# A change to a kernel

A Trainium2 kernel in raw Bass. Each change is traced through the code before it is run; then its result is given, and at the end why.

## The inputs

From the reference program:

~~~python
D_MODEL = 1024
BATCH = 1
SEQ = 256
DEPTH = 2
GRID_W = 64
CTX_LEN = 256
N_MIXERS = 2
GLA_HEADS = 4
GLA_DK = D_MODEL // 2
GLA_DV = D_MODEL
GLA_DK_HEAD = GLA_DK // GLA_HEADS
GLA_DV_HEAD = GLA_DV // GLA_HEADS
GLA_LOW_RANK = 16
GLA_GATE_NORM = 16.0
GLA_CHUNK = 64
ROPE_BASE = 10000.0
NA_HEADS = 16
NA_HEAD_DIM = D_MODEL // NA_HEADS
NA_KH = 8
NA_KW = 16
D_FF = 2816
CONV_W = 3
EPS = 1e-6
DEPTH_2 = 1
N_META = 16
D_MIX = D_MODEL
D_HYENA = D_MIX // 2
D_HGRN = D_MIX - D_HYENA
HYENA_ORDER = 2
SHORT_CONV = 3
FILTER_EMB = 33
FILTER_BANDS = (FILTER_EMB - 1) // 2
FILTER_HIDDEN = 64
DECAY_TARGET = 1e-2
FAST_DECAY_PCT = 0.3
SLOW_DECAY_PCT = 1.5
HGRN_HEAD_DIM = 128
HGRN_HEADS = D_HGRN // HGRN_HEAD_DIM
CHUNK = 64
N_GROUPS = 8
EXPERTS_PER_GROUP = 8
N_EXPERTS = N_GROUPS * EXPERTS_PER_GROUP
TOP_K = 2
D_EXPERT = D_MODEL // 2
MOE_BLOCK = 128
D_HYENA_PROJ = (HYENA_ORDER + 1) * D_HYENA
D_HGRN_PROJ = 5 * D_HGRN
D_IN_PROJ = D_HYENA_PROJ + D_HGRN_PROJ
def setup_inputs(seed=0):
    out = dict(first_inputs(seed))
    for name, value in second_inputs(seed + 1).items():
        if name != "x":
            out[name + "_2"] = value
    return out
def setup_inputs(seed=0):
    import zlib
    import numpy as np
    out = dict(_drawn_inputs(seed))
    spreads = {}
    factors = {'norm1_g': 3.395,
     'norm2_g': 3.411,
     'ffn_conv_b': 3.646,
     'gla_a_b': 3.18,
     'gla_norm_g': 5.121,
     'na_rpb': 7.567,
     'conv_b_2': 2.674,
     'filt_freq_2': 6.135,
     'hyena_norm_2': 5.34,
     'lb_fwd_2': 8.0,
     'lb_bwd_2': 8.0,
     'hgrn_norm_2': 6.954,
     'norm_mix_2': 3.166,
     'norm_ffn_2': 4.088,
     'norm_final_2': 5.642}
    for name, (base, spread) in spreads.items():
        noise = np.random.default_rng([zlib.crc32(name.encode()), seed]).standard_normal(out[name].shape)
        drawn = base * np.exp(spread * noise) if base else spread * noise
        out[name] = __import__('jax').numpy.asarray(drawn.astype(out[name].dtype))
    for name, factor in factors.items():
        out[name] = (out[name] * factor).astype(out[name].dtype)
    return out
~~~

## The kernel

This version passes the check below. Parts that the changes do not touch are left out, as marked.

~~~python
from contextlib import ExitStack
import numpy as np
import concourse.bass as bass
from concourse import mybir
F32 = mybir.dt.float32
F32R = mybir.dt.float32r
I32 = mybir.dt.int32
U32 = mybir.dt.uint32
ALU = mybir.AluOpType
ACT = mybir.ActivationFunctionType
AX_X = mybir.AxisListType.X
P = 128
D = 1024
DC = D // P
NT = 256
TT = 512
D_FF = 2816
FC = D_FF // P
# ... lines 19 to 22 left out
N_META = 16
T2 = N_META + NT
NFFT = 2 * T2
NF = T2 + 1
HY = 512
# ... lines 28 to 43 left out
LOG_EXP = "natural_log_exp_and_others"
# ... lines 45 to 67 left out
    def add(kind, layer, index, kc, w, free, slot, after=None):
# ... lines 69 to 98 left out
def build(nc, d, out):
    ctx = ExitStack()
    with ctx:
        def sb(name, shape, dt=F32):
            return ctx.enter_context(nc.sbuf_tensor("s_" + name, shape, dt))
# ... lines 104 to 111 left out
        S = Sems()
        pb = [ctx.enter_context(nc.psum_tensor(f"bank{i}", [P, 512], F32)) for i in range(8)]
        NRING = 4
        ring, ring_r = zip(*[sb_both(f"ring{k}", [P, 4096]) for k in range(NRING)])
        xT, xT_r = sb_both("xT", [P, DC, TT])
        hT, hT_r = sb_both("hT", [P, DC, TT])
        sq = sb("sq", [P, 2, TT])
        rstd = sb("rstd", [P, TT])
        cols = sb("cols", [P, NCOL])
        ka = sb("ka", [P, KA_N])
# ... lines 122 to 127 stand in the diff
        arena, arena_r = sb_both("arena", [P, AW])
        def carve(start=0, tensor=None, limit=None):
            at = [start]
            flat = arena if tensor is None else tensor
            def take(*shape):
# ... lines 133 to 143 left out
        def col(name, i, n=1, rows=P):
            o = COL[name][0] + i
            return cols[0:rows, o:o + n]
# ... lines 147 to 153 stand in the diff
        g_S_at = t.at[0]
        g_S = t(2, 8, 256)
        kg, g_low, g_aw2 = t(KG_N), t(TT), t(512)
        g_tm, g_tg_at = t(2, TT), t.at[0]
        g_tg, g_tb, g_e2, g_e3, g_dm, g_dk = t(2, TT), t(2, TT), t(2, TT), t(4, TT), t(2, TT), t(2, TT)
        g_e5, g_att, g_n = t(4, 8), t(2, 4 * P), t(8)
        ada_sc, g_aw1_at = t(DC, 32), t.at[0]
# ... lines 161 to 180 left out
        f_hi_rest = carve(f_at - 4 * TT, tensor=arena_r)(FC - DC, TT)
        W_HALF, W_OUT = DC * 256, FC * P
        w_at = AW - 3 * W_HALF
        assert f_at + DC * TT <= w_at and f_at - 4 * TT + (FC - DC) * TT <= w_at - 320
        w_hi = [arena_r[:, w_at + W_HALF * k:w_at + W_HALF * (k + 1)].rearrange("p (c a n) -> p c a n", a=2, n=P) for k in range(3)]
# ... lines 186 to 192 stand in the diff
        IN2_DONE = [("hy_mm", 2 * k + 2) for k in range(6)] + [("hg_mm", 2 * k + 2) for k in range(6)] \
            + [("hg_v_mm", 3), ("hg_v_mm", 6), ("hg_v_mm", 8), ("hg_v_mm", 10)]
        def f_hi(c, T):
            return hT_r[:, c, 0:T] if c < DC else f_hi_rest[:, c - DC, 0:T]
# ... lines 197 to 199 left out
        n_q, n_k, n_v, n_o = t(DC, NT), t(DC, TT), t(4, D), t(DC, NT)
        n_bias, n_s, n_pt = t(4, TT), t(3, TT), t(2, TT)
# ... lines 202 to 211 stand in the diff
        q_q, q_k, q_lf, q_g, q_v = t(HEADS, T2), t(2 * HEADS, T2), t(2 * HEADS, T2), t(2, HY), t(3, HY)
        q_scan, q_mask, lbv, q_n = t(2 * T2), t(2, P), t(16), t(16)
        q_at = t.at[0]
# ... lines 215 to 221 stand in the diff
        assert t0.at[0] <= DC * T2
        f_a, f_h, f_z, f_w12, f_k = t(T2), t(T2), t(T2), t(2, HID), t(T2)
        assert t.at[0] <= w_at
        t.at[0] = w_at
        q_set.append((t(2, T2), t(2, T2), t(2, NT), t(2, NT), t(2, NT), t(2, NT)))
# ... lines 227 to 232 stand in the diff
        r_lg, r_t1, r_t2 = t(2, NG + NE), t(2, NE), t(2, NE)
        r_sm, r_oh, r_M = t(20, 2), t(6, 16), t(3, 2, NE)
# ... lines 235 to 245 left out
        slot_at = [t.at[0], t.at[0] + 4096]
# ... lines 247 to 253 left out
        for n, (_, _, _, kc, w, f, s, after) in enumerate(slabs):
# ... lines 255 to 271 left out
        spec_slab, out2_slab = FIRST["in2"] + 6, FIRST["out2"]
        spec_ring, out2_ring = [slot_of[spec_slab + i] for i in range(2)], [slot_of[out2_slab + i] for i in range(2)]
# ... lines 274 to 281 stand in the diff
        e_in = [(f"slab_in{e_ring[i]}", count[e_ring[i]]) if i in e_ring else (f"expert_in{i}", 0) for i in range(NSLOT)]
        sems = S
        block = ctx.enter_context(nc.Block())
        G_SCALE = 1.0 / GATE_NORM
        g_scan = kg[:, KG["scan"][0]:KG["scan"][0] + TT]
        G_ORDER = [[4, 5, 6, 7, 0, 1, 2, 3], [7, 6, 5, 4, 3, 2, 1, 0]]
        def g_u(i, c):
# ... lines 289 to 299 stand in the diff
        seen = [0, 0]
        def two(h, dr):
            return 2 * (h % 2) + dr
        def norm_plan(name, chunks):
            norms[name] = (seen[0], seen[1])
# ... lines 305 to 311 stand in the diff
        def _(sp):
            sp.dma_start(xT[:, :, :], d["xT"].rearrange("p (c t) -> p c t", t=TT)).then_inc(S["xT_in"], 16)
# ... lines 314 to 321 left out
            def load(n):
# ... lines 323 to 328 left out
                sp.dma_start(e_slot[n % NSLOT], weights[n % 3][n // 3, :, :]).then_inc(S[e_in[n % NSLOT][0]], 16)
            for n in range(3 * GE * MIDDLE):
                load(n)
            sp.wait_ge(S["tables"], 1)
            table = r_tab.bitcast(I32)
            n_extra = sp.value_load(table[0:1, EXTRA:EXTRA + 1], min_val=0, max_val=EXTRA)
            with sp.Fori(0, EXTRA) as j:
                with sp.If(j < n_extra):
# ... lines 337 to 340 left out
                    for part in range(3):
                        v = weights[part][bass.ds(e, 1), :, :].rearrange("o p n -> p (o n)")
                        sp.dma_start(e_slot[part], v).then_inc(S["x_in"], 16)
# ... lines 344 to 347 left out
            sp.dma_start(out[0:P, :], r_h2[:, 0, :]).then_inc(S["stored"], 16)
# ... lines 349 to 358 stand in the diff
                for i, (x, y) in enumerate(((g_e3[:, two(h, p), :], g_qk[:, h, :]), (g_tm[:, p, :], g_qk[:, 4 + h, :]))):
# ... lines 360 to 373 stand in the diff
            pool.wait_ge(S["ffn_out_x"], 3 * DC)
            pool.dma_start(q_scan, d["k_scan2"][:, 0:2 * T2]).then_inc(S["b2_in"], 16)
            pool.dma_start(q_mask, d["k_scan2"][:, 2 * T2:2 * T2 + 2 * P].rearrange("p (a n) -> p a n", n=P)).then_inc(S["b2_in"], 16)
            pool.wait_ge(S["fin_h"], DC)
            for i, (t0, n) in enumerate(TTILE):
                pool.dma_start(w_dft[0:n, i, :], d["k_dft"][t0:t0 + n, :]).then_inc(S["dft_in"], 16)
            for i in range(6):
                f0, n = FT[i % 3]
                pool.dma_start(w_inv[0:n, i, :], d["k_idft"][(i // 3) * NF + f0:(i // 3) * NF + f0 + n, :]).then_inc(S["dft_in"], 16)
            pool.wait_ge(S["mix_h"], DC)
            pool.wait_ge(S["sq_used"], norms["hyena"][0])
            for i, (t0, n) in enumerate(TTILE):
                pool.dma_start(win[i][0:n, :], d["k_win"][t0:t0 + n, :]).then_inc(S["filt_in"], 16)
            pool.wait_ge(S["hg_v_mm"], 8)
            w3 = d["filt_w3_2"].rearrange("p (r o n) -> r p o n", r=2, n=HY)
            for r in range(2):
                pool.dma_start(fw[HID * r:HID * r + HID, :, :], w3[r]).then_inc(S["filt_in"], 16)
# ... lines 391 to 396 left out
        def _(pe):
# ... lines 398 to 400 left out
                return place[n]
# ... lines 402 to 407 stand in the diff
                    norm_chunk(name, c, chunks, bank, T, n)
# ... lines 409 to 417 left out
            def ffn(l, T, norm):
                for i in range(FC):
                    wl = halves_of(place_r[in_slab(l, i // 2)], i % 2)
                    pe.wait_ge(S["w_lo"], W_GLA + (W_FFN + W_NA) * l + i + 1)
                    for a in range(2):
                        b = (2 * i + a) % 6
                        if i >= 3:
                            pe.wait_ge(S["ffn_act" if a else "ffn_conv"], 22 * l + i - 2)
# ... lines 426 to 431 left out
                pe.wait_ge(S["ffn_act"], 22 * l + FC)
                halves = 2 if T == TT else 1
                for m in range(DC):
                    pe.wait_ge(S["w_lo"], W_GLA + (W_FFN + W_NA) * l + FC + m + 1)
                    if m >= 4:
                        pe.wait_ge(S["ffn_out_x"], 16 * l + halves * (m - 3))
                    for c in range(FC):
                        if m == 0:
                            pe.wait_ge(S["f_lo"], FC * l + c + 1)
                        last = split_mm(pb[m % 4][:, 0:T], wo_hi[m % 2][:, c, :], place_r[FIRST[f"ffn{l}_out"] + m][:, c, :], f_hi(c, T), f_lo[:, c, 0:T],
# ... lines 442 to 447 stand in the diff
                    if m >= 4:
# ... lines 449 to 454 left out
            def ada_products(g, bank, o):
                w = got(ada_slab(g))
                for c in range(DC):
                    for j in range(4):
                        last = mm(bank[32 * j:32 * j + 32, o:o + P], ada_sc[:, c, :], w[:, c, P * j:P * j + P], start=c == 0, stop=c == DC - 1,
                                  skip_group_check=True)
# ... lines 461 to 465 left out
            def ada_turn(g):
# ... lines 467 to 469 left out
                pe.transpose(pb[2 + g % 2][:, 0:P], ada_rows_sb[:, g % 2, :], ident).then_inc(S["ada_tr"], 1)
# ... lines 471 to 474 left out
            def late_turn(b):
                pe.wait_ge(S["ada_row"], ADA_EARLY + b + 1)
                k, (l, s) = ADA_BATCH[b], divmod(ADA_AT[b], ADA_N)
                mm(pb[5][:, 3 * P:3 * P + 8 * k], ident, col("ada_b2", 96 * l + 8 * s, 8 * k), start=True, stop=False, skip_group_check=True)
                for i in range(k):
# ... lines 480 to 486 stand in the diff
            for g in range(ADA_EARLY):
# ... lines 488 to 491 left out
            def rope_turn(u):
# ... lines 493 to 495 left out
                mm(pb[4 + u % 2][:, 0:NT], kg[:, 0:128], g_qk[:, u, 0:NT], start=True, stop=True).then_inc(S["rope_mm"], 1)
# ... lines 497 to 575 left out
            def scan_out(h):
# ... lines 577 to 580 left out
                for tt in range(4):
                    bank, o = pb[6 + tt // 2], 256 * (tt % 2)
                    for dr in range(2):
                        mm(bank[:, o:o + 256], g_att[:, dr, P * tt:P * tt + P], g_v[:, tt, 256 * h:256 * h + 256], start=dr == 0, stop=False,
                           skip_group_check=True)
# ... lines 586 to 621 left out
            for m in range(DC):
# ... lines 623 to 625 left out
                for k in range(6 if m < 4 else 0, DC):
                    last = mm(pb[m % 4][:, :], w[:, k, 128 * (m % 4):128 * (m % 4) + 128], g_qk[:, 4 * (k % 2) + k // 2, :], start=k == 0, stop=k == DC - 1,
                              skip_group_check=True)
# ... lines 629 to 694 left out
            project("na_out", lambda k: n_o[:, k, :], NT, 2 * DC, 1, "n2_1")
            pe.wait_ge(S["proj_x"], 3 * DC)
# ... lines 697 to 705 stand in the diff
                    wh, wl, o = w_half[k % 3], half(place_r[FIRST["in2"] + k // 2], k % 2), 128 * (u % 2)
                    pe.wait_ge(S["w_lo"], W_IN2 + k + 1)
                    if u >= 4:
                        pe.wait_ge(S[ev], ahead + u - 3)
                    elif prev:
                        pe.wait_ge(S[prev[0]], prev[1] - 3 + u)
                    for c in range(DC):
                        if slab + u == 0:
                            pe.wait_ge(S["h_lo"], 4 * DC + c + 1)
# ... lines 715 to 724 stand in the diff
            pe.wait_ge(S["hg_ev"], 12)
            for k in range(12, 16):
                wh, wl = w_half[k % 3], half(place_r[FIRST["in2"] + k // 2], k % 2)
                pe.wait_ge(S["w_lo"], W_IN2 + k + 1)
                for u, (t0, m) in enumerate(H_TILES if k < 14 else H_TILES[:2]):
# ... lines 730 to 734 left out
            def head_scores(h):
# ... lines 736 to 740 left out
                for dr in range(2):
                    for tt in range(2):
                        o, t0 = P * (2 * dr + tt), P * tt
# ... lines 744 to 754 left out
                for dr in range(2):
                    for tt in range(2):
                        o, t0 = P * (2 * dr + tt), N_META + P * tt
                        pe.transpose(pb[3][:, o:o + P], tm[:, dr, t0:t0 + P], ident)
                pe.transpose(pb[5][0:N_META, 3 * P:4 * P], tm[:, 0, 0:N_META], ident).then_inc(S["kd_tr"], 1)
# ... lines 760 to 768 left out
            def head_out(h):
# ... lines 770 to 775 left out
                for tt in range(2):
# ... lines 777 to 780 left out
                    for i, (c, dr, st) in enumerate(terms):
                        r0 = CH * (c % 2)
                        last = mm(bank[r0:r0 + CH, o:o + P], qe3[:, dr, CH * c:CH * c + CH], q_S[:, st, :], start=False, stop=i == len(terms) - 1,
                                  skip_group_check=True)
# ... lines 785 to 879 left out
            w2 = [got(FIRST["out2"] + hf) for hf in range(2)]
            TH = [(i, hf) for i in range(2) for hf in range(2)]
            def residual_and_scan(b):
# ... lines 883 to 889 stand in the diff
            residual_and_scan(0)
            norm_sum("hyena", HC, 3, T2, 512)
            for b in range(1, 4):
                if b == 3:
                    pe.wait_ge(S["rstd_ready"], norms["hyena"][1] + 1)
                residual_and_scan(b)
            pe.wait_ge(S["hyena_y"], HC)
            for b, (i, hf) in enumerate(TH):
                t0 = N_META + P * i
# ... lines 899 to 951 left out
            def combine_mm(buf, k, n):
                i, hf = TH[k]
# ... lines 954 to 1003 left out
            pe.wait_ge(S["tables"], 1)
            n_extra = pe.value_load(r_tab.bitcast(I32)[0:1, EXTRA:EXTRA + 1], min_val=0, max_val=EXTRA)
            with pe.Fori(0, EXTRA) as j:
                with pe.If(j < n_extra):
# ... lines 1008 to 1016 left out
                    gate_up(1, e_xw[:, 1, :, 0:32], [e_slot[part].rearrange("p (c n) -> p c n", n=DE) for part in range(2)]).then_inc(S["x_pe"], 1)
# ... lines 1018 to 1022 left out
                    down(1, e_slot[2].rearrange("p (c n) -> p c n", n=D)).then_inc(S["x_pe"], 1)
# ... lines 1024 to 1033 left out
        def _(act):
            table = [None]
            TABLE_OF = {ACT.Exp: LOG_EXP, ACT.Ln: LOG_EXP, ACT.Silu: ACT.Silu, ACT.Sigmoid: ACT.Sigmoid, ACT.Sin: ACT.Sin}
            def tables(name):
                if table[0] != name:
                    act.preload_act_table_set(LOG_EXP) if name == LOG_EXP else act.preload_act_table(name)
                    table[0] = name
            def A(out, in_, func, **kw):
                if func in TABLE_OF:
                    tables(TABLE_OF[func])
                return act.activation(out, in_, func, **kw)
            act.dma_start(cols[:, :], d["cols"]).then_inc(S["cols_in"], 16)
            act.dma_start(ka[:, :], d["k_a"]).then_inc(S["ka_in"], 16)
            act.dma_start(kg, d["k_g"]).then_inc(S["gla_in"], 16)
            act.dma_start(g_aw1, d["gla_aw1"].rearrange("p (c n) -> p c n", n=48)).then_inc(S["gla_in"], 16)
# ... lines 1049 to 1055 stand in the diff
                if g >= 2:
                    act.wait_ge(S["ada_tr"], g - 1)
# ... lines 1058 to 1067 left out
            def copies(n, mmsem, evsem, bank, dst, func=ACT.Copy, scale=None, ahead=0):
                for u in range(n):
# ... lines 1070 to 1072 left out
                    A(o, b, func, **({} if scale is None else {"scale": scale(u)})).then_inc(S[evsem], 1)
# ... lines 1074 to 1076 left out
            def square(q0, c, s, made=None):
                if made:
# ... lines 1079 to 1085 stand in the diff
                    square(q0, c, src(c), made)
# ... lines 1087 to 1093 stand in the diff
                A(rstd[:, 0:T], pb[bank][:, 0:T], ACT.Ln, bias=eps[:, 0:1]).then_inc(S["rstd_ln"], 1)
                act.wait_ge(S["rstd_ln"], i + 1)
                A(rstd[:, 0:T], rstd[:, 0:T], ACT.Exp, scale=-0.5).then_inc(S["rstd_ready"], 1)
# ... lines 1097 to 1109 left out
            def ffn_w_in_hi(l, i):
# ... lines 1111 to 1114 left out
                A(w_hi[i % 3], halves_of(place[n], i % 2), ACT.Copy).then_inc(S["w_hi"], 1)
            def half_hi(k, slab, done, before=None):
                n = FIRST[slab] + k // 2
                act.wait_ge(S[landed[n][0]], landed[n][1])
                if k >= 3:
                    act.wait_ge(S[done[k - 3][0]], done[k - 3][1])
                elif before:
                    act.wait_ge(S[before[0]], before[1])
                A(w_half[k % 3], half(place[n], k % 2), ACT.Copy).then_inc(S["w_hi"], 1)
            def ffn_w_out_hi(l, m):
# ... lines 1125 to 1128 left out
                else:
                    act.wait_ge(S["ffn_out_mm"], 8 * l + m - 1)
                A(wo_hi[m % 2], place[n], ACT.Copy).then_inc(S["w_hi"], 1)
            def ffn_out_prepared(l, T):
# ... lines 1133 to 1135 left out
                for c in range(FC):
                    A(f_hi(c, T), f_act[:, c, 0:T], ACT.Copy).then_inc(S["f_hi"], 1)
                ffn_w_out_hi(l, 1)
            def ffn_out(l, T, name, made):
                q0, _ = norms[name]
# ... lines 1141 to 1147 stand in the diff
                        ffn_w_in_hi(l, i + 2)
                    tables(ACT.Silu)
# ... lines 1150 to 1152 left out
                    A(f_t1[:, i % 4, 0:T], pb[2 * i % 6][:, 0:T], ACT.Identity, bias=col("fcb", FC * l + i),
                      scale=col("fcw", (3 * l + 1) * FC + i)).then_inc(S["ffn_mid"], 1)
                    act.wait_ge(S["ffn_conv"], 22 * l + i + 1)
# ... lines 1156 to 1161 left out
            A(g_aw1_hi, g_aw1, ACT.Copy).then_inc(S["w_hi"], 1)
            for g in range(ADA_EARLY):
                ada_read(g)
            def gla_w_in_hi(k):
# ... lines 1166 to 1171 left out
                A(g_w_hi[k % 2 + (2 if k >= 8 else 0)], half(place[n], k % 2), ACT.Copy).then_inc(S["w_hi"], 1)
# ... lines 1173 to 1189 left out
            def gate_log(hd):
# ... lines 1191 to 1195 left out
                A(e2, pb[4][:, :], ACT.Abs, bias=col("gab", HEADS * dr + h)).then_inc(S["gl_act"], 1)
                act.wait_ge(S["gl_act"], 3 * hd + 1)
                A(e2, e2, ACT.Exp, scale=-1.0).then_inc(S["gl_act"], 1)
                act.wait_ge(S["gl_act"], 3 * hd + 2)
                A(e2, e2, ACT.Ln, bias=one1[:, 0:1]).then_inc(S["gl_act"], 1)
# ... lines 1201 to 1221 left out
            def scan_norm(h):
                r = g_n[:, 4 * (h % 2):4 * (h % 2) + 4]
                act.wait_ge(S["o_mm"], h + 1)
                for tt in range(4):
                    o = 256 * (tt % 2)
                    A(sq[:, tt // 2, o:o + 256], pb[6 + tt // 2][:, o:o + 256], ACT.Square, accum_out=r[:, tt:tt + 1]).then_inc(S["o_ev"], 1)
                act.wait_ge(S["o_ev"], 6 * h + 4)
                A(r, r, ACT.Ln, bias=eps[:, 0:1], scale=1.0 / 256).then_inc(S["o_ev"], 1)
                act.wait_ge(S["o_ev"], 6 * h + 5)
                A(r, r, ACT.Exp, scale=-0.5).then_inc(S["o_ev"], 1)
            def y_turned(h):
                act.wait_ge(S["gla_y_tr"], h + 1)
                for e in range(2):
                    A(g_qk[:, 4 * e + h, :], pb[6 + e][:, :], ACT.Copy, scale=col("gng", e)).then_inc(S["gla_y_ev"], 1)
# ... lines 1236 to 1268 left out
            squares("n2_0", DC, lambda c: xT[:, c, :], ("proj_x", 0, 2))
            root_factor("n2_0", DC, 7, TT)
            act.wait_ge(S["mod_ready"], 2)
# ... lines 1272 to 1278 stand in the diff
            for u in range(16):
                if u % 2 == 0:
                    half_hi(u // 2 + 2, "na", NA_DONE, ("ffn_out_mm", DC))
                if u < 8:
                    copy("na_q_mm", u + 1, "na_q_ev", pb[u % 4][:, 0:NT], n_q[:, u, :], scale=64.0 ** -0.5)
# ... lines 1284 to 1291 left out
            def na_exp(i):
                act.wait_ge(S["na_max"], i + 1)
                A(n_s[:, i % 3, :], n_s[:, i % 3, :], ACT.Exp, bias=n_mx[:, i % 3, 1:2], accum_out=n_rs[:, i % 3, 0:1]).then_inc(S["na_exp"], 1)
# ... lines 1295 to 1311 left out
                ffn_w_in_hi(1, i)
# ... lines 1313 to 1325 stand in the diff
            def in2_hi(k):
                half_hi(k, "in2", IN2_DONE, ("ffn_out_mm", 2 * DC))
            in2_hi(1)
            for u in range(12):
# ... lines 1330 to 1336 stand in the diff
                if u % 2 == 0:
                    in2_hi(u // 2 + 8)
                copy("hg_mm", u + 1, "hg_ev", pb[u % 4][:, 0:T2], q_lf[:, 2 * (u % 4) + u // 4, :], func=ACT.Sigmoid)
# ... lines 1340 to 1347 left out
            A(q_lf[:, :, :], q_lf[:, :, :], ACT.Ln).then_inc(S["hg_lf"], 1)
# ... lines 1349 to 1351 left out
            def head_decays(h):
# ... lines 1353 to 1357 left out
                A(e2, tg, ACT.Exp, scale=-1.0).then_inc(S["decay"], 1)
                A(tg, tg, ACT.Exp).then_inc(S["decay"], 1)
                A(e3, main(tb), ACT.Exp).then_inc(S["decay"], 1)
                A(main(tm), main(tm), ACT.Exp).then_inc(S["decay"], 1)
                A(tm[:, 0, 0:N_META], tm[:, 0, 0:N_META], ACT.Exp).then_inc(S["decay"], 1)
# ... lines 1363 to 1368 left out
            def head_norm(h):
                r = q_n[:, 2 * h:2 * h + 2]
                act.wait_ge(S["o_mm"], A_O + h + 1)
                for tt in range(2):
                    A(f_z[:, P * tt:P * tt + P], pb[6 + h % 2][:, P * tt:P * tt + P], ACT.Square, accum_out=r[:, tt:tt + 1]).then_inc(S["o_ev"], 1)
                act.wait_ge(S["o_ev"], A_EV + 4 * h + 2)
                A(r, r, ACT.Ln, bias=eps[:, 0:1], scale=1.0 / P).then_inc(S["o_ev"], 1)
                act.wait_ge(S["o_ev"], A_EV + 4 * h + 3)
                A(r, r, ACT.Exp, scale=-0.5).then_inc(S["o_ev"], 1)
# ... lines 1378 to 1384 left out
            for o, sign in ((f_h, 1.0), (f_hn, -1.0)):
                A(o[0:HID, :], f_k[0:HID, :], ACT.Sin).then_inc(S["filt_sin"], 1)
                A(o[HID:2 * HID, :], f_k[0:HID, :], ACT.Sin, scale=sign).then_inc(S["filt_sin"], 1)
# ... lines 1388 to 1425 left out
            for b in range(4):
                i, hf = b // 2, b % 2
# ... lines 1428 to 1502 left out
        def _(dve):
            steps = [0]
            w_count = [0]
            def step(ins):
                steps[0] += 1
                ins.then_inc(S["dve_step"], 1)
                dve.wait_ge(S["dve_step"], steps[0])
            TTn, STT, TS = dve.tensor_tensor, dve.scalar_tensor_tensor, dve.tensor_scalar
            def rsq(name, T):
                q0, i = norms[name]
# ... lines 1513 to 1518 left out
                dve.sem_inc(S["norm_done"], 1)
            def norm_plain(name, T, chunks, dst, src, gain, done):
                rsq(name, T)
                for c in range(chunks):
                    STT(out=dst(c), in0=src(c), scalar=gain(c), in1=rstd[:, 0:T], op0=ALU.mult, op1=ALU.mult).then_inc(S[done], 1)
                dve.wait_ge(S[done], chunks)
                dve.sem_inc(S["norm_done"], 1)
# ... lines 1526 to 1531 left out
            def taps(dst, src, w0, w2, halves, done):
                n = dst.shape[1] // halves
                dv = dst.rearrange("p (a n) -> p a n", n=n)
                sv = src.rearrange("p (a n) -> p a n", n=n)
                step(STT(out=dv[:, :, 1:n], in0=sv[:, :, 0:n - 1], scalar=w0, in1=dv[:, :, 1:n], op0=ALU.mult, op1=ALU.add))
                STT(out=dv[:, :, 0:n - 1], in0=sv[:, :, 1:n], scalar=w2, in1=dv[:, :, 0:n - 1], op0=ALU.mult, op1=ALU.add)\
                    .then_inc(S[done], 1)
            def w_rest(view, view_r, hi):
                w_count[0] += 1
                dve.wait_ge(S["w_hi"], w_count[0])
# ... lines 1542 to 1545 left out
            def half_lo(k, slab):
                n = FIRST[slab] + k // 2
                w_rest(half(place[n], k % 2), half(place_r[n], k % 2), w_half[k % 3])
# ... lines 1549 to 1554 left out
            def ffn(l, T):
                for c in range(DC):
                    h_rest(2 * l + 1, c, hT[:, c, 0:T], hT_r[:, c, 0:T], h_hi[:, c, 0:T])
                def conv(i):
                    dve.wait_ge(S["ffn_mid"], 22 * l + i + 1)
# ... lines 1560 to 1569 left out
                for c in range(FC):
                    dve.wait_ge(S["f_hi"], FC * l + c + 1)
                    TTn(f_lo[:, c, 0:T], f_act[:, c, 0:T], f_hi(c, T).bitcast(F32), ALU.subtract).then_inc(S["f_lo"], 1)
                ffn_w_out_lo(l, 1)
# ... lines 1574 to 1579 stand in the diff
                v = pb[2 + g % 2][:, 0:P].rearrange("p (j n) -> p j n", n=32)[:, :, 0:2]
                TTn(mod[:, 0, 4 * g:4 * g + 4, :], v, col("ada_b2", 8 * g, 8).rearrange("p (j n) -> p j n", n=2), ALU.add).then_inc(S["ada_mod"], 1)
            def ada_gain(l, w):
                g = col(("n1", "n2")[w], DC * l, DC).unsqueeze(2).to_broadcast([P, DC, 2])
                return STT(out=modA[:, l, w, :, :], in0=mod[:, l, 24 * w + 8:24 * w + 16, :], scalar=1.0, in1=g, op0=ALU.add, op1=ALU.mult)
            norm_mod("n1_0", 0, TT)
            dve.wait_ge(S["cols_in"], 16)
            dve.wait_ge(S["w_hi"], 1)
# ... lines 1588 to 1601 left out
            for u in range(8):
# ... lines 1603 to 1606 left out
                TTn(g_tm[:, 0, 0:NT], pb[4 + u % 2][:, 0:NT], sin, ALU.mult).then_inc(S["rope_s"], 1)
# ... lines 1608 to 1613 left out
            def gate_min(hd):
# ... lines 1615 to 1619 left out
                TS(tm, pb[4][:, :], col("gab", HEADS * dr + h), 0.0, ALU.add, ALU.min).then_inc(S["gl_min"], 1)
# ... lines 1621 to 1721 left out
            for m in range(DC):
                residual(m, "proj_mm", "proj_x", m % 4, TT, 0, 2)
# ... lines 1724 to 1730 stand in the diff
            for k in range(1, 12):
                half_lo(k, "na")
# ... lines 1733 to 1750 left out
            for m in range(DC):
                residual(m, "proj_mm", "proj_x", m % 4, NT, 1, 2, DC)
# ... lines 1753 to 1769 stand in the diff
            dve.sem_inc(S["lb_diff"], 1)
            half_lo(8, "in2")
# ... lines 1772 to 1775 left out
            for u in range(8):
                if u % 2 == 0 and u:
                    half_lo(8 + u // 2, "in2")
                dve.wait_ge(S["hg_ev"], u + 1)
# ... lines 1780 to 1790 left out
            def head_cumulate(h):
# ... lines 1792 to 1805 left out
                TTn(tm[:, 0, 0:N_META], tb[:, 0, N_META - 1:N_META].to_broadcast([P, N_META]), tb[:, 0, 0:N_META], ALU.subtract).then_inc(S["cum"], 1)
# ... lines 1807 to 1918 left out
            for b in range(4):
                i, hf = b // 2, b % 2
# ... lines 1921 to 2011 left out
            def combined(k):
                i, hf = k // 2, k % 2
# ... lines 2014 to 2068 left out
                    dve.sem_inc(S["tables"], 1)
# ... lines 2070 to 2211 left out
~~~

## The check

Each version is built for the chip and then run in the instruction-level simulator with its race detector on. The run must end, and the outputs must be finite and agree with the reference within bounds. A version can fail by a data race, a semaphore race, a deadlock, NaN or inf, wrong values, a read of memory that it has not written, or a refusal by the build. The simulator fills memory that was never written with NaN and refuses most reads of bytes that still belong to an earlier tile. The race detector takes semaphore waits and drains, with what follows from them, as order. Queue order serves between TensorE's matmuls and transposes, except in the row-tile case below; on another engine it does not order a compute instruction's write after an earlier compute instruction's read, whatever the distance. It also counts as data races, when nothing orders them, two engines on one PSUM bank and 32-partition quadrant, reads included; two matmuls from different row tiles of one tiling mode into one bank and quadrant; and two Pool instructions in which different Q7 cores both read or both write the same 16 partitions, the cores being counted from each operand's start partition. A wait on an engine's compute instruction covers its earlier compute instructions. Most reads of SBUF or PSUM bytes last written under another tensor's name are refused, padding included.

## Change 1, to the kernel above

~~~diff
--- before.py
+++ after.py
@@ -122,6 +122,9 @@
         ones = sb("ones", [P, 4, P])
         one1 = sb("one1", [P, P])
         eps = sb("eps", [P, 1])
+        g12 = sb("g12", [P, DC])
+        meta = ones[:, 1, :].rearrange("p (c n) -> p c n", n=N_META)
+        meta_sq = ones[:, 2, :].rearrange("p (c n) -> p c n", n=N_META)
         mod = sb("mod", [P, 2, 48, 2])
         modA = sb("modA", [P, 2, 2, DC, 2])
         AW = (nc.sbuf_bytes_remaining // 4 if not callable(nc.sbuf_bytes_remaining) else nc.sbuf_bytes_remaining() // 4) - 64
@@ -147,7 +150,7 @@
         ident = ka[:, 0:128]
         in_chunk = [ka[:, 128:256], ka[:, 256:384]]
         striu = ka[:, 384:512]
-        ON = {1024: ones[:, 0, :], 256: ones[:, 1, :], 128: ones[:, 2, :], 512: ones[:, 3, :]}
+        ON = {1024: ones[:, 0, :], 512: ones[:, 3, :]}
         NA_BANK = [pb[0], pb[1], pb[6]]
         t = carve()
         g_qk, g_v = t(8, TT), t(4, D)
@@ -186,7 +189,7 @@
         wo_hi = [arena_r[:, o:o + W_OUT].rearrange("p (c n) -> p c n", n=P) for o in (AW - W_OUT, w_at)]
         def half(w, k):
             return w[:, :, 256 * k:256 * k + 256]
-        w_half = [w.rearrange("p c a n -> p c (a n)") for w in w_hi]
+        w_half = [w_hi[i].rearrange("p c a n -> p c (a n)") for i in (2, 0, 1)]
         GLA_DONE = [("gla_qk_mm", 2 * k + 2) for k in range(4)] + [("gla_v_mm", 4 * k + 4) for k in range(4)] \
             + [("gla_r_mm", 4 * k + 4) for k in range(4)]
         NA_DONE = [("na_q_mm", 2 * k + 2) for k in range(4)] + [("na_k_mm", 2 * k + 2) for k in range(4)] + [("na_v_mm", 4 * k + 4) for k in range(4)]
@@ -202,10 +205,10 @@
         n_mx, n_rs = t(3, 4), t(3, 4)
         hflat = hT[:, :, :].rearrange("p a b -> p (a b)")
         xflat = xT[:, :, :].rearrange("p a b -> p (a b)")
-        zT = hflat[:, 0:DC * T2].rearrange("p (a b) -> p a b", b=T2)
-        h2T = xflat[:, 0:DC * T2].rearrange("p (a b) -> p a b", b=T2)
-        w_dft = hflat[:, DC * T2:DC * T2 + 3 * 2 * NF].rearrange("p (a b) -> p a b", b=2 * NF)
-        w_inv = xflat[:, DC * T2:DC * T2 + 6 * T2].rearrange("p (a b) -> p a b", b=T2)
+        zT = xflat[:, 0:DC * NT].rearrange("p (a b) -> p a b", b=NT)
+        h2T = hflat[:, 0:DC * T2].rearrange("p (a b) -> p a b", b=T2)
+        w_dft = xflat[:, DC * T2:DC * T2 + 3 * 2 * NF].rearrange("p (a b) -> p a b", b=2 * NF)
+        w_inv = hflat[:, DC * T2:DC * T2 + 6 * T2].rearrange("p (a b) -> p a b", b=T2)
         t = carve()
         y_cat, hy_u = t(DC, T2), t(12, T2)
         b2_at = t.at[0]
@@ -215,7 +218,7 @@
         q_att, q_kdt, q_S = t(4, P), t(5, P), t(7, P)
         assert t.at[0] <= q_at + DC * T2
         h2_hi = carve(q_at, tensor=arena_r)(DC, T2)
-        h2_lo = xT_r[:, :, :].rearrange("p a b -> p (a b)")[:, 0:DC * T2].rearrange("p (a b) -> p a b", b=T2)
+        h2_lo = hT_r[:, :, :].rearrange("p a b -> p (a b)")[:, 0:DC * T2].rearrange("p (a b) -> p a b", b=T2)
         t0 = carve(0)
         t.at[0] = q_at + DC * T2
         q_set = [(t0(2, T2), t0(2, T2), t0(2, NT), t0(2, NT), t(2, NT), t(2, NT))]
@@ -227,6 +230,8 @@
         fw = t(2, HY)
         f_hn = f_a
         win = [sq[:, 0, :], sq[:, 1, :], rstd[:, :]]
+        sqf = sq[:, :, :].rearrange("p a b -> p (a b)")
+        r_12, r_ln, r_t = sqf[:, 0:T2], sqf[:, T2:T2 + NT], sqf[:, T2 + NT:2 * T2 + NT]
         t = carve(b2_at)
         u_tok, yf = t(3, HY), t(6, HY)
         t = carve()
@@ -274,8 +279,8 @@
         spec = [ring[r][:, 0:6 * HY].rearrange("p (a b) -> p a b", b=HY) for r in spec_ring]
         hy_tmp = ring[spec_ring[0]][:, 6 * HY:8 * HY].rearrange("p (a b) -> p a b", b=HY)
         f_hs, f_hd = [ring[r][:, 0:6 * HY].rearrange("p (o a b) -> p o a b", o=2, b=HY) for r in out2_ring]
-        e_slot = [arena[:, slot_at[0]:slot_at[0] + 4096], arena[:, slot_at[1]:slot_at[1] + 4096], ring[spec_ring[0]][:, :], xflat,
-                  ring[spec_ring[1]][:, :], hflat, ring[out2_ring[0]][:, :], ring[out2_ring[1]][:, :]]
+        e_slot = [arena[:, slot_at[0]:slot_at[0] + 4096], arena[:, slot_at[1]:slot_at[1] + 4096], ring[spec_ring[0]][:, :], hflat,
+                  ring[spec_ring[1]][:, :], xflat, ring[out2_ring[0]][:, :], ring[out2_ring[1]][:, :]]
         first_free = [("gate_y", 6 * HEADS), ("gate_y", 6 * HEADS), ("yf", 6), ("idft_mm", 2 * HC), ("idft_mm", 2 * HC), ("z_mm", 4),
                       ("proj_mm", 19), ("proj_mm", 20)]
         e_ring = {2: spec_ring[0], 4: spec_ring[1], 6: out2_ring[0], 7: out2_ring[1]}
@@ -289,11 +294,14 @@
             return pb[2 + c % 2][:, 256 * (i % 4 // 2):256 * (i % 4 // 2) + 256]
         def block32(x, late):
             return x.rearrange("p (c n) -> p c n", n=CH)[:, :, CH // 2 * late:CH // 2 * late + CH // 2]
+        A_CONV = 2 * FC
         H_TILES = [(N_META, 128), (N_META + 128, 128), (0, N_META)]
         A_CUM, A_DECAY, A_DECAYED, A_ATT, A_KD, A_U, A_STATE, A_O, A_EV, A_GATE = 8, 56, 32, 8, 8, 16, 56, 4, 24, 16
         H_U = [{0: (4, 1), 1: (5, 0), 2: (4, 2)}, {2: (4, 3), 3: (5, 1), 1: (5, 2)}]
         H_FROM = [{0: 0, 1: 1, 2: 2, 3: 3}, {2: 4, 1: 5, 0: 6}]
         HY_BANKS = [((0, 1, 2), ((3, 4), (5, 6), (3, 4)), (0, 1, 2, 7)), ((4, 5, 6), ((0, 1), (2, 3), (0, 1)), (4, 5, 6, 7))]
+        def main1(x):
+            return x[:, N_META:T2]
         def main(x):
             return x[:, :, N_META:T2]
         norms = {}
@@ -305,7 +313,7 @@
             seen[0] += chunks
             seen[1] += 1
         norm_plan("n1_0", DC)
-        for name in ("n2_0", "n1_1", "n2_1", "fin", "mix"):
+        for name in ("n2_0", "n1_1", "n2_1", "fin"):
             norm_plan(name, DC)
         norm_plan("hyena", HC)
         @block.sync
@@ -349,10 +357,10 @@
             sp.wait_ge(S["stored"], 32)
         @block.gpsimd
         def _(pool):
-            for i, n in enumerate((1024, 256, 128, 512)):
+            for i, n in ((0, 1024), (3, 512)):
                 pool.memset(ones[:, i, :], 1.0 / n).then_inc(S["ones_set"], 1)
             pool.memset(one1[:, :], 1.0).then_inc(S["ones_set"], 1)
-            pool.memset(ada_sc, 0.0).then_inc(S["sc_zero"], 1)
+            pool.memset(ada_sc, 0.0).then_inc(S["zeroed"], 1)
             pool.memset(eps[:, :], EPS).then_inc(S["ones_set"], 1)
             for hd in range(8):
                 h, p = hd // 2, hd % 2
@@ -360,14 +368,14 @@
                     pool.wait_ge(S["decay"], 7 * hd + 5 + i)
                     pool.tensor_tensor(x, x, y, ALU.mult).then_inc(S["late_decayed"], 1)
             pool.wait_ge(S["na_v_mm"], 16)
+            pool.dma_start(meta, d["metaT"].rearrange("(c p) t -> p c t", p=P)).then_inc(S["meta_in"], 16)
             pool.memset(n_bias[:, :, :], 0.0).then_inc(S["zeroed"], 1)
-            pool.wait_ge(S["zeroed"], 1)
+            pool.wait_ge(S["zeroed"], 2)
             for i in range(2 * NA_H):
                 if i >= 4:
                     pool.wait_ge(S["na_add"], i - 3)
                 pool.dma_start(n_bias[:, i % 4, 0:NT], d["na_bias"][i // 2, i % 2]).then_inc(S[f"na_bias_in{i % 4}"], 16)
             pool.wait_ge(S["ffn_out_mm"], 2 * DC)
-            pool.dma_start(zT[:, :, 0:N_META], d["metaT"].rearrange("(c p) t -> p c t", p=P)).then_inc(S["meta_in"], 16)
             pool.dma_start(f_z[0:EMB, :], d["k_zT"]).then_inc(S["b2_in"], 16)
             pool.dma_start(f_w12[0:EMB, 0, :], d["filt_w1_2"]).then_inc(S["b2_in"], 16)
             pool.dma_start(f_w12[0:HID, 1, :], d["filt_w2_2"]).then_inc(S["b2_in"], 16)
@@ -402,6 +410,8 @@
             def norm_chunk(name, c, chunks, bank, T, n):
                 q0, _ = norms[name]
                 pe.wait_ge(S["sq_ready"], q0 + c + 1)
+                if name == "fin":
+                    T = TT
                 mm(pb[bank][:, 0:T], ON[n], sq[:, (q0 + c) % 2, 0:T], start=c == 0, stop=c == chunks - 1).then_inc(S["sq_used"], 1)
             def norm_sum(name, chunks, bank, T, n):
                 for c in range(chunks):
@@ -442,6 +452,10 @@
                                         c == 0, c == FC - 1)
                     last.then_inc(S["ffn_out_mm"], 1)
                     residual_norm(norm, m, T)
+                    if l and m == 3:
+                        pe.wait_ge(S["mix_act"], 1)
+                        for c in range(DC):
+                            mm(pb[6][:, 0:N_META], ON[1024], meta_sq[:, c, :], start=c == 0, stop=c == DC - 1)
             def project(slab, src, T, ahead, per, norm):
                 for m in range(DC):
                     w = got(FIRST[slab] + m // 4)
@@ -480,7 +494,7 @@
                     o = 3 * P + 8 * i
                     last = mm(pb[5][:, o:o + 8].rearrange("p (j n) -> p j n", n=2), ada_late_sb[:, i, :], ada_sel, start=False, stop=True, skip_group_check=True)
                 last.then_inc(S["ada_tr"], 1)
-            pe.wait_ge(S["ones_set"], 6)
+            pe.wait_ge(S["ones_set"], 4)
             norm_sum("n1_0", DC, 7, TT, 1024)
             pe.wait_ge(S["ka_in"], 16)
             pe.wait_ge(S["sc_ready"], 1)
@@ -697,9 +711,6 @@
             pe.wait_ge(S["rstd_ready"], norms["n2_1"][1] + 1)
             ffn(1, NT, "fin")
             pe.wait_ge(S["ffn_out_x"], 3 * DC)
-            pe.wait_ge(S["rstd_ready"], norms["fin"][1] + 1)
-            norm_sum("mix", DC, 7, T2, 1024)
-            pe.wait_ge(S["rstd_ready"], norms["mix"][1] + 1)
             def in2(slab, units, name, ev, prev, ahead=0):
                 for u in range(units):
                     k = 2 * slab + u // 2
@@ -715,10 +726,10 @@
                         last = split_mm(pb[u % 4][:, 0:T2], wh[:, c, o:o + 128], wl[:, c, o:o + 128], h2_hi[:, c, :], h2_lo[:, c, :],
                                         c == 0, c == DC - 1)
                     last.then_inc(S[name], 1)
-            in2(0, 12, "hy_mm", "hy_conv", None)
+            in2(0, 12, "hy_mm", "ffn_conv", None, A_CONV)
             pe.wait_ge(S["b2_in"], 80)
             mm(pb[4][0:HID, 0:T2], f_w12[0:EMB, 0, :], f_z[0:EMB, :], start=True, stop=True).then_inc(S["filt_mm"], 1)
-            in2(3, 8, "hg_mm", "hg_ev", ("hy_conv", 12))
+            in2(3, 8, "hg_mm", "hg_ev", ("ffn_conv", A_CONV + 12))
             in2(5, 4, "hg_mm", "hg_ev", ("hg_ev", 8), 8)
             pe.wait_ge(S["filt_sin"], 1)
             mm(pb[5][0:HID, 0:T2], f_w12[0:HID, 1, :], f_h[0:HID, :], start=True, stop=True).then_inc(S["filt_mm"], 1)
@@ -883,7 +894,7 @@
                 i, hf = TH[b]
                 t0 = N_META + P * i
                 for c in range(4):
-                    last = mm(pb[b][:, P * c:P * c + P], zT[:, 4 * hf + c, t0:t0 + P], ident, start=c == 0, stop=False, skip_group_check=True)
+                    last = mm(pb[b][:, P * c:P * c + P], zT[:, 4 * hf + c, P * i:P * i + P], ident, start=c == 0, stop=False, skip_group_check=True)
                 last.then_inc(S["z_mm"], 1)
                 for k in range(4, DC):
                     mm(pb[b][:, :], y_cat[:, k, t0:t0 + P], w2[hf][:, k, :], start=False, stop=False, skip_group_check=True)
@@ -1049,7 +1060,7 @@
             for dr in range(2):
                 act.dma_start(g_aw2[32 * dr:32 * dr + 16, :], d["gla_a_w2"][dr]).then_inc(S["gla_in"], 16)
             act.wait_ge(S["cols_in"], 16)
-            act.wait_ge(S["sc_zero"], 1)
+            act.wait_ge(S["zeroed"], 1)
             A(ada_sc[:, :, 0:2], col("c2", 0, 2 * DC).rearrange("p (c n) -> p c n", n=2), ACT.Silu).then_inc(S["sc_ready"], 1)
             def ada_read(g):
                 act.wait_ge(S["ada_mm"], g + 1)
@@ -1079,7 +1090,10 @@
                     act.wait_ge(S[made[0]], made[1] + made[2] * (c + 1))
                 if q0 + c >= 2:
                     act.wait_ge(S["sq_used"], q0 + c - 1)
-                A(sq[:, (q0 + c) % 2, 0:s.shape[1]], s, ACT.Square).then_inc(S["sq_ready"], 1)
+                last = A(sq[:, (q0 + c) % 2, 0:s.shape[1]], s, ACT.Square)
+                if q0 == norms["fin"][0]:
+                    last = A(sq[:, (q0 + c) % 2, NT:TT], s, ACT.Square, scale=col("fin", c))
+                last.then_inc(S["sq_ready"], 1)
             def squares(name, chunks, src, made=None):
                 q0, _ = norms[name]
                 for c in range(chunks):
@@ -1087,7 +1101,7 @@
             def root_factor(name, chunks, bank, T):
                 q0, i = norms[name]
                 tables(LOG_EXP)
-                act.wait_ge(S["ones_set"], 6)
+                act.wait_ge(S["ones_set"], 4)
                 act.wait_ge(S["sq_used"], q0 + chunks)
                 if i >= 1:
                     act.wait_ge(S["norm_done"], i)
@@ -1141,7 +1155,10 @@
                 for m in range(DC):
                     if m + 2 < DC:
                         ffn_w_out_hi(l, m + 2)
+                    if m == DC - 1:
+                        half_hi(0, "in2" if l else "na", None, ("ffn_out_mm", DC * l + DC - 1))
                     square(q0, m, xT[:, m, 0:T], made)
+                tables(LOG_EXP)
             def ffn(l, T):
                 for i in range(FC):
                     if i + 2 < FC:
@@ -1272,7 +1289,6 @@
             modulate("n2_0", 0, 1, TT)
             ffn(0, TT)
             ffn_out(0, TT, "n1_1", ("ffn_out_x", 0, 2))
-            half_hi(0, "na", NA_DONE, ("ffn_out_mm", DC))
             root_factor("n1_1", DC, 7, TT)
             modulate("n1_1", 1, 0, TT)
             half_hi(1, "na", NA_DONE, ("ffn_out_mm", DC))
@@ -1313,13 +1329,21 @@
             squares("n2_1", DC, lambda c: xT[:, c, 0:NT], ("proj_x", 2 * DC, 1))
             root_factor("n2_1", DC, 7, NT)
             modulate("n2_1", 1, 1, NT)
+            act.wait_ge(S["meta_in"], 16)
+            A(meta_sq, meta, ACT.Square).then_inc(S["mix_act"], 1)
             ffn(1, NT)
             ffn_out(1, NT, "fin", ("ffn_out_x", 2 * DC, 1))
-            root_factor("fin", DC, 7, NT)
-            act.wait_ge(S["meta_in"], 16)
-            squares("mix", DC, lambda c: zT[:, c, :], ("fin_h", 0, 1))
-            half_hi(0, "in2", IN2_DONE, ("ffn_out_mm", 2 * DC))
-            root_factor("mix", DC, 7, T2)
+            q0, i = norms["fin"]
+            act.wait_ge(S["sq_used"], q0 + DC)
+            act.wait_ge(S["norm_done"], i)
+            A(r_ln, pb[7][:, 0:NT], ACT.Ln, bias=eps[:, 0:1]).then_inc(S["rstd_ln"], 1)
+            act.wait_ge(S["rstd_ln"], i + 1)
+            A(main1(r_12), r_ln, ACT.Exp, scale=-1.0).then_inc(S["mix_act"], 1)
+            A(rstd[:, 0:NT], r_ln, ACT.Exp, scale=-0.5).then_inc(S["rstd_ready"], 1)
+            act.wait_ge(S["mix_dve"], 1)
+            A(r_t, r_t, ACT.Ln, bias=eps[:, 0:1]).then_inc(S["mix_act"], 1)
+            act.wait_ge(S["mix_act"], 3)
+            A(r_t, r_t, ACT.Exp, scale=-0.5).then_inc(S["mix_act"], 1)
             for c in range(DC):
                 act.wait_ge(S["mix_h"], c + 1)
                 A(h2_hi[:, c, :], h2T[:, c, :], ACT.Copy).then_inc(S["h_hi"], 1)
@@ -1330,7 +1354,7 @@
                 if u % 2 == 0:
                     in2_hi(u // 2 + 2)
                 act.wait_ge(S["hy_mm"], u + 1)
-                A(hy_u[:, u, :], pb[u % 4][:, 0:T2], ACT.Identity, bias=col("cb2", u), scale=col("cw2", 12 + u)).then_inc(S["hy_mid"], 1)
+                A(hy_u[:, u, :], pb[u % 4][:, 0:T2], ACT.Identity, bias=col("cb2", u), scale=col("cw2", 12 + u)).then_inc(S["ffn_mid"], 1)
             act.wait_ge(S["lb_diff"], 1)
             A(lbv[:, 0:8], lbv[:, 0:8], ACT.Exp).then_inc(S["lb_exp"], 1)
             for u in range(8):
@@ -1574,6 +1598,8 @@
                 for m in range(DC):
                     if m + 2 < DC:
                         ffn_w_out_lo(l, m + 2)
+                    if m == DC - 1:
+                        half_lo(0, "in2" if l else "na")
                     residual(m, "ffn_out_mm", "ffn_out_x", m % 4, T, l, 5, DC * l)
             def ada_column(g):
                 dve.wait_ge(S["ada_tr"], g + 1)
@@ -1724,7 +1750,6 @@
             norm_mod("n2_0", 1, TT)
             ffn(0, TT)
             dve.wait_ge(S["ffn_out_x"], 2 * DC)
-            half_lo(0, "na")
             norm_mod("n1_1", 2, TT)
             for c in range(DC):
                 h_rest(2, c, hT[:, c, :], hT_r[:, c, :], h_hi[:, c, :])
@@ -1753,17 +1778,37 @@
             norm_mod("n2_1", 3, NT)
             ffn(1, NT)
             dve.wait_ge(S["ffn_out_x"], 3 * DC)
-            norm_plain("fin", NT, DC, lambda c: zT[:, c, N_META:T2], lambda c: xT[:, c, 0:NT], lambda c: col("fin", c), "fin_h")
-            half_lo(0, "in2")
-            norm_plain("mix", T2, DC, lambda c: h2T[:, c, :], lambda c: zT[:, c, :], lambda c: col("nmix", c), "mix_h")
+            dve.wait_ge(S["mix_act"], 1)
+            step(TTn(g12[:, :], col("fin", 0, DC), col("nmix", 0, DC), ALU.mult))
+            step(TTn(meta, meta, col("nmix", 0, DC).unsqueeze(2).to_broadcast([P, DC, N_META]), ALU.mult))
+            dve.wait_ge(S["sq_used"], norms["fin"][0] + DC)
+            dve.tensor_copy(r_t[:, 0:N_META], pb[6][:, 0:N_META])
+            dve.wait_ge(S["mix_act"], 2)
+            TTn(main1(r_t), pb[7][:, NT:TT], main1(r_12), ALU.mult).then_inc(S["mix_dve"], 1)
+            dve.wait_ge(S["rstd_ready"], norms["fin"][1] + 1)
+            dve.wait_ge(S["mix_act"], 4)
+            dve.wait_ge(S["mix_dve"], 1)
+            TTn(main1(r_12), main1(r_t), rstd[:, 0:NT], ALU.mult).then_inc(S["mix_dve"], 1)
+            step(TTn(h2T[:, :, 0:N_META], meta, r_t[:, 0:N_META].unsqueeze(1).to_broadcast([P, DC, N_META]), ALU.mult))
+            dve.wait_ge(S["mix_dve"], 2)
+            def mixed(c):
+                STT(out=main1(h2T[:, c, :]), in0=xT[:, c, 0:NT], scalar=g12[:, c:c + 1], in1=main1(r_12), op0=ALU.mult, op1=ALU.mult).then_inc(S["mix_h"], 1)
+            for c in range(2):
+                mixed(c)
             for c in range(DC):
+                if c + 2 < DC:
+                    mixed(c + 2)
                 h_rest(4, c, h2T[:, c, :], h2_lo[:, c, :], h2_hi[:, c, :])
+            for c in range(DC):
+                STT(out=zT[:, c, :], in0=xT[:, c, 0:NT], scalar=col("fin", c), in1=rstd[:, 0:NT], op0=ALU.mult, op1=ALU.mult).then_inc(S["fin_h"], 1)
+                dve.wait_ge(S["fin_h"], c + 1)
+            dve.sem_inc(S["norm_done"], 1)
             half_lo(1, "in2")
             for u in range(12):
                 if u % 2 == 0:
                     half_lo(u // 2 + 2, "in2")
-                dve.wait_ge(S["hy_mid"], u + 1)
-                taps(hy_u[:, u, :], pb[u % 4][:, 0:T2], col("cw2", u), col("cw2", 24 + u), 1, "hy_conv")
+                dve.wait_ge(S["ffn_mid"], A_CONV + u + 1)
+                taps(hy_u[:, u, :], pb[u % 4][:, 0:T2], col("cw2", u), col("cw2", 24 + u), 1, "ffn_conv")
             lb = col("lb", 0, 16).rearrange("p (a r c) -> p a r c", r=2, c=4)
             lv = lbv.rearrange("p (a c) -> p a c", c=4)
             step(TTn(lv[:, 0:2, :], lb[:, :, 1, :], lb[:, :, 0, :], ALU.subtract))
~~~

### Trace

1. Diff, in order.
- Allocation: adds `g12`; puts `meta` and `meta_sq` in `ones[:, 1]` and `ones[:, 2]` (8*16 = 128 columns each). `ON` loses 256 and 128.
- `w_half` becomes `w_hi[2], w_hi[0], w_hi[1]`.
- `zT` and `w_dft` move to `xflat`; `h2T`, `w_inv` and `h2_lo` move to hT. `r_12, r_ln, r_t` are laid in `sq`. `e_slot[3]` and `e_slot[5]` swap.
- `A_CONV = 44`; `hy_mid`/`hy_conv` become `ffn_mid`/`ffn_conv`; the "mix" norm goes.
- Pool: two `ones` memsets fewer, `sc_zero` becomes `zeroed`, the meta DMA moves earlier.
- PE: "fin" sums 512 columns, meta sums go to `pb[6]`, `ones_set` waits become 4, the norm waits before in2 go.
- ACT and DVE: a second square for fin, `half_hi(0)`/`half_lo(0)` inside the last ffn_out trip, and a fused fin/mix norm on `mix_act`/`mix_dve`.

2. Pool counts. `ones_set` now gets 2 + 1 + 1 = 4, matching both printed waits. `zeroed` reaches 1 at the `ada_sc` memset and 2 at `n_bias`, which comes after `na_v_mm >= 16`, far behind ACT's wait for 1. That second increment cannot stand in for the first.

3. Does the early half 0 overwrite weights in use? `W_HALF = 2048`, `W_OUT = 2816`, `w_at = AW - 6144`. `wo_hi[0]` is AW-2816..AW and `wo_hi[1]` is AW-6144..AW-3328. Half 0 now writes `w_hi[2]`, AW-2048..AW. It waits for `("ffn_out_mm", DC * l + DC - 1)`, so m = 0..6 are done, including m = 6 in `wo_hi[0]`; m = 7 reads `wo_hi[1]`, which is disjoint. Halves 1 and 2 wait for the full `ffn_out_mm`. ACT and DVE both place half 0 after output weight 7, so the `w_hi` count keeps its order.

4. The fin/mix arithmetic. `pb[7][:, 0:256]` is mean(x²) and `pb[7][:, 256:512]` is mean((fin·x)²). `r_12` = exp(-ln) = r², `r_t` = second mean times r², then Ln with eps and Exp(-0.5). The product with `rstd` and `g12` gives the composed norm. Meta takes its mean from `pb[6]`. The algebra agrees.

5. Order in that block. `mix_act` goes 1 (meta_sq), 2 (r_12), 3 (Ln), 4 (Exp). ACT reads `pb[7]` first; DVE reads it after `mix_act` 2, so the bank is not shared. The `r_t[:, 0:N_META]` copy waits for `sq_used` 40, behind the `pb[6]` matmuls issued after m = 3, and the later `mix_dve` increment covers it for ACT. The rewrite of `r_12` waits for `mix_dve` 1. `rstd_ln` and `rstd_ready` reach 5 for fin (index 4), and `norm_done` gets its one increment, as hyena at index 5 needs.

6. Is `zT` overwriting unread xT? Chunk c writes 256c..256c+255 and reads 512c..512c+255. Chunk 0 is exactly in place; chunk 2 writes 512..767, which chunk 1 read, and `dve.wait_ge(S["fin_h"], c + 1)` orders that. Chunk 7 writes 1792..2047. All `mixed` reads are finished, since the last `h_rest` depends on ACT's copy after `mix_h` 8. `w_dft` and `w_inv` wait for `fin_h` 8; the f_hi readers in hT ended with `ffn_out_x` 24. The `win` DMAs into `sq`/`rstd` wait for `mix_h` and, earlier, `fin_h`.

7. Renamed conv counts: after both ffns the count is 2*22 = 44. hy unit 4 waits 44+1, unit 11 waits 52; the first hg units wait 53..56. These fit twelve increments.

8. The permutation reaches one more place: what shares the `w_hi` area late in in2? `t.at[0] = w_at` is followed by `q_set.append((t(2, T2), t(2, T2), t(2, NT), t(2, NT), t(2, NT), t(2, NT)))`, which takes 2*544 + 4*512 = 3136 columns. Then `fw = t(2, HY)` takes 1024, so `fw` is w_at+3136..w_at+4160. The body of `take` is left out, but any rounding could only move `fw` further up.

9. `w_hi[1]` is w_at+2048..4096 and `w_hi[2]` is w_at+4096..6144. `fw` thus covers the last 960 columns of the former and the first 64 of the latter.

10. Who is in these buffers when `fw` is written? Pool does `pool.wait_ge(S["hg_v_mm"], 8)`, then `pool.dma_start(fw[HID * r:HID * r + HID, :, :], w3[r])`. IN2_DONE sets the ends of the `hg_v_mm` halves: k = 12 at 3, 13 at 6, 14 at 8, 15 at 10. So 8 proves k = 12, 13 and 14 finished; k = 15 has two units left, `H_TILES[:2]`.

11. Half 15 is `w_half[15 % 3]` = `w_half[0]`. Before the change that was `w_hi[0]`, w_at..w_at+2048, disjoint from `fw`: the wait for 8 was enough. Now it is `w_hi[2]`, and columns 4096..4159 are its c = 0, columns 0..63. PE's `wh` for k = 15 names this buffer for units 9 and 10, and ACT's `A(w_half[k % 3], ...)` for half 15 waits on `hg_v_mm` only for `done[12]`, 3.

12. Does another line hold the DMA back? The last Pool waits ahead of it are `fin_h`, `mix_h`, `sq_used` at `norms["hyena"][0]` (40, reached in ffn 1) and `hg_v_mm` 8. None follows unit 9 or 10. On the PE side, units 9 and 10 wait for half 15's `w_lo`, whose chain through ACT and DVE has no printed dependence on this DMA. The DMA's last 64 columns (o = 1, n = 448..511) over both 64-partition blocks and PE's reads of half 15 are therefore unordered. The matmul lines at 730 to 734 are left out, but half 15 is the weight for those units and its c = 0 columns are part of the product.

13. Weighing. Norm algebra, semaphore counts, the bank 7 hand-off, zT's overlap and the early half 0 all close. The permutation of `w_half` moves half 15 under `fw`, while the unchanged wait at 8 lets the DMA start two matmul groups early. The detector should meet it on every schedule as a write against PE's reads; corrupted filter or in2 values would only follow. The forecast is a data race between the `filt_w3_2` load and the last `hg_v_mm` half of in2.

Verdict before the run: it fails with a data race (chance of passing: 6 in 100).

### Result

The version failed with a data race.

~~~text
RaceCondition: Single-core race (core 0)
WRITE(s_arena) without proper synchronization with prior op READ(s_arena_r) which is DVE instruction #844, but this WRITE is only synchronized with DVE instructions through #829. The current op is SDMA packets on SWDGE queue 0 (qPoolDynamic) engines 0,1,2,3,4,5,6,7,8,9,10,11,12,13,14,15 (#50 on engine 0).
Prior Instruction I-17951 : DVE TensorTensor wait:S[w_hi]>=101 out=[dt.float32r@s_ring3_r_set+256:[[4096, 128], [512, 8], [1, 256]]] in=[dt.float32@s_ring3_set+256:[[4096, 128], [512, 8], [1, 256]], dt.float32@s_arena_r_set+23032:[[25080, 128], [1, 2048]]] op=AluOpType.subtract  update:S[w_lo]++1
Current Instruction I-790 :  PL DMACopy wait:S[hg_v_mm]>=8 out=[dt.float32@s_arena_set+22072:[[25080, 64], [1, 1024]]] in=[dt.float32@in_filt_w3_2_set:[[2048, 64], [1, 1024]]] queue=qPoolDynamic mode=Copy oob_is_err=True cce_op=AluOpType.bypass single_packet=False ant_dge_precooked=False  update:S[filt_in]+=16
~~~

## Trying a fix

Steps 8 to 12 found it: `fw` at 22072..23096 meets half 15 from 23032. The message's reader is DVE's subtract, not PE's matmul. The Pool wait must be 10: units 9 and 10 follow half 15's `w_lo`, so one count covers DVE, ACT and PE.

~~~diff
--- before.py
+++ after.py
@@ -393,5 +393,5 @@
             for i, (t0, n) in enumerate(TTILE):
                 pool.dma_start(win[i][0:n, :], d["k_win"][t0:t0 + n, :]).then_inc(S["filt_in"], 16)
-            pool.wait_ge(S["hg_v_mm"], 8)
+            pool.wait_ge(S["hg_v_mm"], 10)
             w3 = d["filt_w3_2"].rearrange("p (r o n) -> r p o n", r=2, n=HY)
             for r in range(2):
~~~

Ten is the last count in `IN2_DONE`, so the wait can be met, and none of the printed work before units 9 and 10 needs `fw`. Both `filt_w3_2` loads then follow every access to half 15. What remains open is the second `q_set`, now over halves 13 and 14: the waits ahead of its writers are left out, but those halves finish before half 15, which lay there earlier. A fault hidden later in the program is the main risk. Chance of passing: 85 in 100.

The patched version passed the check.

The run confirms the wait: with 10, both `filt_w3_2` loads follow units 9 and 10 and the DVE and ACT work before them. The lines that raise `hg_v_mm` are left out: that units 9 and 10 bring it to ten is read from `IN2_DONE`, and the run, which ended, agrees. The run also met no fault over the second `q_set`, but the waits that order its users are left out. This cures the fault and gives up the load's overlap with those two units. Carving `fw` elsewhere is another remedy.

## Why change 1 failed

The rule comes from the check's text: the race detector takes semaphore waits and drains, with what follows from them, as order. The load, issued by Pool, and the subtract on DVE share no queue, so the load must be ordered in that way after every earlier read and write of its bytes. Before the change `w_half[0]` was `w_hi[0]`, below `fw`. There `fw` lay over halves 13 and 14, which the wait for 8 covers. A chip would be exposed too: the Trainium skill's "Trainium Architecture — The Big Picture" calls unsynced concurrent access to the same memory a real hazard.

The trace in hindsight. The forecast was right about the fault. Steps 8 to 11 decided it. Step 13 is false in "a write against PE's reads": the reported prior operation is a DVE subtract, `half_lo(15)`, a reader that steps 11 and 12 did not list, naming PE's reads and ACT's copy. It reads `w_half[0]` at 23032 and a ring half that starts at column 256, so `k` is odd, and the wait for 8 already covers the subtracts of the halves up to 14. PE's reads are left open by the same wait, but the message does not show them. Step 12 leaned on the left-out matmul lines only for those PE reads. The result settles the doubt in step 8 about rounding in `take`: the offset of `fw` is exactly 3136 above `w_at`. The patched version's pass bears out that no second fault of the change was hidden behind this one in the simulator.

To carry over. When a change permutes which buffer a rotation index uses, recompute every region carved over those buffers, and check that each later write there, by a DMA or an engine, is ordered after every earlier read and write of the bytes it shares with the indices now living there, on every engine, including the one that computes the low part.
